# A change to a kernel

A Trainium2 kernel in raw Bass for eight cores. Each change is traced through the code before it is run; then its result is given, and at the end why.

## The inputs

From the reference program:

~~~python
D_MODEL = 1024
BATCH = 8
SEQ = 2048
DEPTH = 1
DEC_BATCH = 128
DEC_SEQ = 1
PAST_LEN = 16384
D_A = D_MODEL // 2
G_A = 4
GC_A = D_A // G_A
WINDOWS = (2, 4, 8, 16)
POOL_BUF = max(WINDOWS) - 1
D_B = D_MODEL // 2
G_B = 4
C_B = D_B // G_B
CHUNK = 128
D_IN = 2 * D_A + 3 * D_B + 2 * D_MODEL
EPS = 1e-6
def setup_inputs(seed: int = 0) -> dict:
    key = jax.random.key(seed)
    ks = jax.random.split(key, 24)
    f = jnp.float32
    nrm = lambda k, s, sc: jax.random.normal(k, s, f) * sc
    return {
        "x_prompt": nrm(ks[0], (BATCH, SEQ, D_MODEL), 1.0),
        "x_sample": nrm(ks[1], (DEC_BATCH, DEC_SEQ, D_MODEL), 1.0),
        "state_pool": nrm(ks[2], (DEPTH, DEC_BATCH, POOL_BUF, D_A), 0.6),
        "c_prompt": nrm(ks[3], (BATCH, D_MODEL), 1.0),
        "c_sample": nrm(ks[4], (DEC_BATCH, D_MODEL), 1.0),
        "w_ada": nrm(ks[5], (DEPTH, D_MODEL, 3 * D_MODEL), 0.5 * D_MODEL ** -0.5),
        "b_ada": nrm(ks[6], (DEPTH, 3 * D_MODEL), 0.02),
        "norm_gain": 1.0 + nrm(ks[7], (DEPTH, D_MODEL), 0.05),
        "w_in": nrm(ks[8], (DEPTH, D_MODEL, D_IN), D_MODEL ** -0.5),
        "pool_w": nrm(ks[9], (DEPTH, G_A, GC_A, GC_A), GC_A ** -0.5),
        "pool_b": nrm(ks[10], (DEPTH, G_A, GC_A), 0.02),
        "pool_scale": 1.0 + nrm(ks[11], (DEPTH, D_A), 0.1),
        "sgu_ln_g": 1.0 + nrm(ks[12], (DEPTH, D_B), 0.05),
        "sgu_ln_b": nrm(ks[13], (DEPTH, D_B), 0.02),
        "sgu_w": nrm(ks[14], (DEPTH, G_B, CHUNK, CHUNK), CHUNK ** -0.5),
        "sgu_b": 1.0 + nrm(ks[15], (DEPTH, G_B, CHUNK), 0.1),
        "w_branch_a": nrm(ks[16], (DEPTH, D_A, D_MODEL), D_A ** -0.5),
        "w_branch_b": nrm(ks[17], (DEPTH, D_B, D_MODEL), D_B ** -0.5),
        "w_out": nrm(ks[18], (DEPTH, D_MODEL, D_MODEL), D_MODEL ** -0.5),
        "final_gain": 1.0 + nrm(ks[19], (D_MODEL,), 0.05),
    }
~~~

## The kernel

This version passes the check below. Parts that the changes do not touch are left out, as marked.

~~~python
import numpy as np
import concourse.bass as bass
import concourse.mybir as mybir
from concourse.bass_utils import run_bass_kernel_spmd
F32, BF16 = mybir.dt.float32, mybir.dt.bfloat16
AF = mybir.ActivationFunctionType
ALU = mybir.AluOpType
D = 1024
T = 2048
NS = 16
DA = 512
DIN = 4608
PBUF = 15
EPS = 1e-6
WINDOWS = (2, 4, 8, 16)
C_A, C_GA, C_U, C_V, C_GB, C_MA, C_MB = 0, 512, 1024, 1536, 2048, 2560, 3584
NCOL = NS + T
PIECES = ((0, 414), (414, 828), (828, 1240), (1240, 1652), (1652, 2064))
PCOL = 414
SAMPLE = 16
K_SHIFT, K_SCALE, K_NG, K_PB, K_PSC, K_LNG, K_LNB, K_W00, K_INVC, K_ALL = 0, 8, 16, 24, 28, 32, 36, 40, 44, 108
NC_MOD, NC_GATE = 17, 33
SBUF_BASE = 16512
SBUF_LIMIT = 229344
O_HT = SBUF_BASE
O_XHI = O_HT + 8 * NCOL * 2
O_C = O_XHI + 8 * D * 4
O_UG = O_C + 8 * NCOL * 2
O_SGA = O_UG + 4 * NCOL * 2
O_RING = O_SGA + 4 * NCOL * 2
N_SLOT, SLOT = 7, 8192
O_CONST = O_RING + N_SLOT * SLOT
TEMP = 14464
O_TEMP = SBUF_LIMIT - TEMP
WEIGHTS = ("scale0", "scale1", "shift0", "shift1", "a", "v", "u", "gb", "ga",
           "ma0", "mb0", "bab0", "ma1", "mb1", "bab1", "gate0", "gate1", "out0", "out1")
class Count:
    def __init__(self):
        self.total, self.place = {}, {}
    def up(self, sem, key, by=1):
        self.total[sem] = self.total.get(sem, 0) + by
        self.place[sem, key] = self.total[sem]
        return by
    def at(self, sem, key):
        return self.place.get((sem, key), 1)
class Waits:
    def __init__(self, engine):
        self.engine, self.passed = engine, {}
    def wait_ge(self, sem, value):
        if self.passed.get(sem.name, 0) < value:
            self.engine.wait_ge(sem, value)
            self.passed[sem.name] = value
# ... lines 53 to 61 left out
    for half in range(2):
# ... lines 63 to 68 left out
def emit(count):
    nc = bass.Bass("TRN2", target_bir_lowering=False)
    def din(name, shape, dt=F32):
        return nc.dram_tensor(name, list(shape), dt, kind="ExternalInput").ap()
    def dout(name, shape, dt=F32):
        return nc.dram_tensor(name, list(shape), dt, kind="ExternalOutput").ap()
# ... lines 75 to 77 left out
    cT_l = din("cT_l", [128, 8 * NC_GATE])
# ... lines 79 to 92 left out
    k_ident = din("k_ident", [128, 128])
# ... lines 94 to 101 left out
    def sb(name, shape, dt, at):
        return nc.alloc_sbuf_tensor_at(name, list(shape), dt, offset=at)
    hT = sb("hT", [128, 8, NCOL], BF16, O_HT)
    ug = sb("ug", [128, 4, NCOL], BF16, O_UG)
    sga = sb("sga", [128, 4, NCOL], BF16, O_SGA)
    vn = sb("vn", [128, 16, 512], BF16, O_C)
    apool = sb("apool", [128, 4, NCOL], BF16, O_C + 16384)
    mergedT = sb("mergedT", [128, 8, NCOL], BF16, O_C)
    x_in = ([sb(f"xin{t}", [128, D], F32, O_UG + t * 4096) for t in range(4)]
            + [sb(f"xin{t}", [128, D], F32, O_SGA + (t - 4) * 4096) for t in range(4, 8)]
            + [sb(f"xhi{t}", [128, D], F32, O_XHI + (t - 8) * 4096) for t in range(8, 16)]
            + [sb("xins", [NS, D], F32, O_C + 8192)])
    x_out = ([sb(f"xlo{t}", [128, D], F32, O_HT + t * 4096) for t in range(8)] + x_in[8:16]
             + [sb("xouts", [NS, D], F32, O_SGA + 8192)])
    slot_of = {}
    for n, name in enumerate(WEIGHTS):
        at_ = O_RING + (n % N_SLOT) * SLOT
        if name.startswith("bab"):
            slot_of[name] = sb("w_" + name, [128, 2, 4, 512], BF16, at_)
        elif name[:-1] in ("scale", "shift"):
            slot_of[name] = sb("w_" + name, [128, 4, D], BF16, at_)
        else:
            slot_of[name] = sb("w_" + name, [128, 8, 512], BF16, at_)
    off = [O_CONST]
    def const(name, shape, dt):
        n = {F32: 4, BF16: 2}[dt]
        for d_ in shape[1:]:
            n *= d_
        here = off[0]
        off[0] += (n + 31) // 32 * 32
        assert off[0] <= O_TEMP, (name, off[0] - O_TEMP)
        return sb(name, shape, dt, here)
    ident_f = const("ident_f", [128, 128], F32)
# ... lines 135 to 139 left out
    small = const("small", [128, K_ALL], F32)
    pb2 = const("pb2", [128, 4], F32)
    s1 = const("s1", [128, 8, NC_MOD], F32)
    shift = const("shift", [128, 8, NC_MOD], F32)
    cT = const("cT", [128, 8, NC_GATE], BF16)
    aT = const("aT", [128, 4, 32], F32)
    psumT = const("psumT", [128, 4, NS], F32)
    negh = const("negh", [128, 1], F32)
# ... lines 148 to 150 left out
    xn = [sb(f"xn{i}", [128, D], BF16, (O_TEMP if i < 4 else O_UG) + i % 4 * 2048) for i in range(8)]
    xn_s = sb("xns", [NS, D], BF16, O_C + 12288)
    vg = [sb(f"vg{i}", [128, 512], F32, O_TEMP + 8192 + i * 2048) for i in range(3)]
    cT_f = sb("cTf", [128, 8, NC_GATE], F32, O_TEMP + 8192)
    h_mid = sb("hmid", [128, 8, NS], F32, O_TEMP + 8192 + 2048)
# ... lines 156 to 169 left out
    W_PT = 1040
# ... lines 171 to 180 left out
    banks = [nc.alloc_psum_tensor(f"pbk{i}", [128, 512], F32) for i in range(8)]
    S = {}
    def s(name):
        if name not in S:
            S[name] = nc.alloc_semaphore(name)
        return S[name]
    up, at = count.up, count.at
    w_ada_v = w_ada.rearrange("(k p) n -> p k n", p=128)
# ... lines 189 to 192 left out
    w_from = {"scale0": w_ada_v[:, 0:4, D:2 * D], "scale1": w_ada_v[:, 4:8, D:2 * D],
              "shift0": w_ada_v[:, 0:4, 0:D], "shift1": w_ada_v[:, 4:8, 0:D],
# ... lines 195 to 198 left out
        w_from[name] = w_in_v[:, :, col:col + 512]
    w_last = {"scale0": ("mod", "scale"), "scale1": ("mod", "scale"), "shift0": ("mod", "shift"), "shift1": ("mod", "shift"),
              "a": ("a", 3, 4), "v": ("v", SAMPLE), "u": ("u", 3, 4), "gb": ("gb", 3, 4), "ga": ("ga", 3, 4),
# ... lines 202 to 206 left out
    order = [("const", "first"), ("c",)]
    order += [("W", n) for n in ("scale0", "scale1", "shift0", "shift1", "a", "v")]
    for t in (0, 1, 2, 3, SAMPLE):
        order += [("X", t), ("root", t, t + 1), ("xn", t)]
    order += [("T", 0), ("T", "s"), ("mod", "scale"), ("mod", "shift"), ("E", 0), ("E", "s"), ("a", 0)]
    for b in range(4):
        if b == 3:
            order += [("a", 3), ("a", 4), ("const", "rest")]
        for i in range(4):
            t = 4 * b + i
            if b == 0:
                order += [("X", t + 4), ("root", t + 4, t + 5), ("xn", t + 4)]
                order += [("T", 1), ("E", 1)] if i == 3 else []
            order += [("v", t)]
            if b < 2 and i > 0:
                order += [("X", t + 7)]
            if t > 0:
                order += [("vn", t - 1)]
        if b < 2:
            n = 4 * b + 8
            order += [("X", n + 3), ("root", n, n + 4)] + [("xn", t) for t in range(n, n + 4)]
            order += [("a", b + 1), ("T", b + 2), ("E", b + 2)]
# ... lines 229 to 235 left out
    def next_step(wanted):
        return [steps.pop(0)] if wanted and steps else []
# ... lines 238 to 254 left out
    for half in range(2):
# ... lines 256 to 267 left out
    rows = {t: 128 for t in range(16)} | {SAMPLE: NS}
# ... lines 269 to 272 left out
    bank_of = {}
    def columns(t):
        return slice(0, NS) if t == SAMPLE else slice(NS + t * 128, NS + (t + 1) * 128)
    def last_block(p):
        return (PIECES[p][1] - 1 - NS) // 512
    def x_rows(t):
        return xs if t == SAMPLE else xp[t * 128:(t + 1) * 128, :]
    def pe_program(e):
# ... lines 281 to 283 left out
        def bank(key, sem, by):
            j = n_bank[0] % 8
            n_bank[0] += 1
            if held[j]:
                pe.wait_ge(s(held[j][0]), at(*held[j]))
            held[j], bank_of[key] = (sem, by), banks[j]
            return banks[j]
        def wait_weights(name):
            if name == "v":
                pe.wait_ge(s("d_v_low"), 16)
            pe.wait_ge(s("d_" + name), at("d_" + name, 1))
        def wait_h(b):
            for q in range(b + 1):
                pe.wait_ge(s("hD"), at("hD", (q, 5)))
                pe.wait_ge(s("hA"), at("hA", (q, 7)))
        def feature_major(key, name, j, p, sem, by):
            bk, (c0, c1), w = bank(key, sem, by), PIECES[p], slot_of[name]
            wait_weights(name)
            for k in range(8):
                ins = e.matmul(bk[:, 0:c1 - c0], w[:, k, j * 128:(j + 1) * 128], hT[:, k, c0:c1], start=k == 0, stop=k == 7)
            ins.then_inc(s("bank"), up("bank", key))
        for stage, *at_ in order:
            if stage == "T" and at_[0] == "s":
                bk = bank(("T", "s"), "hS", 0)
                pe.wait_ge(s("ident_b"), at("ident_b", 0))
                pe.wait_ge(s("xn"), at("xn", SAMPLE))
                o = bk[:, :].bitcast(BF16)
                for k in range(8):
                    ins = e.transpose(o[:, k * NS:(k + 1) * NS], xn_s[:, k * 128:(k + 1) * 128], ident_b[0:NS, 0:NS])
                ins.then_inc(s("xT"), up("xT", SAMPLE))
            elif stage == "T":
                b = at_[0]
                views = []
                for q in range(4):
                    bk = bank(("T", b, q), "hD" if q < 3 else "hA", (b, (1, 3, 5, 7)[q]))
                    views.append(bk[:, :].bitcast(BF16))
                pe.wait_ge(s("ident_b"), at("ident_b", 0))
                for i in range(4):
                    t = 4 * b + i
                    pe.wait_ge(s("xn"), at("xn", t))
                    for k in range(8):
                        c0 = (k % 2) * 512 + i * 128
                        ins = e.transpose(views[k // 2][:, c0:c0 + 128], xn[x_order.index(t) % 8][:, k * 128:(k + 1) * 128], ident_b[:, :])
                    ins.then_inc(s("xT"), up("xT", t))
            elif stage == "mod":
                which = at_[0]
                bk = bank(("mod", which), "s1" if which == "scale" else "shift", 0)
                pe.wait_ge(s("silu_c"), at("silu_c", 0))
                wait_weights(which + "0")
                wait_weights(which + "1")
                for n in range(8):
                    for k in range(8):
                        ins = e.matmul(bk[:, n * NC_MOD:(n + 1) * NC_MOD], slot_of[f"{which}{k // 4}"][:, k % 4, n * 128:(n + 1) * 128],
                                       cT[:, k, 0:NC_MOD], start=k == 0, stop=k == 7)
                ins.then_inc(s("bank"), up("bank", ("mod", which)))
            elif stage == "a":
                p = at_[0]
                wait_h(last_block(p))
                pe.wait_ge(s("hS"), at("hS", 0))
                for g in range(4):
                    feature_major(("a", g, p), "a", g, p, "a", (g, p))
            elif stage == "v":
                t = at_[0]
                P = rows[t]
# ... lines 348 to 350 left out
                bk = bank(("v", t), "vg", t)
# ... lines 352 to 354 left out
            elif stage == "tail":
# ... lines 356 to 368 left out
                pe.wait_ge(s("a"), at("a", (3, 4)))
# ... lines 370 to 451 left out
    def act_program(e):
        act = Waits(e)
        def full(key):
            act.wait_ge(s("bank"), at("bank", key))
            return bank_of[key]
        for t in (1, 3):
            e.dma_start(out=x_in[t][:, :], in_=x_rows(t)).then_inc(s(f"d_x{t}"), up(f"d_x{t}", 0, 16))
        for stage, *at_ in order:
# ... lines 460 to 462 left out
            elif stage == "X":
                t = at_[0]
                P = rows[t]
# ... lines 466 to 473 left out
                else:
                    out = xn_s
                e.activation(out[0:P, :], x_in[t][0:P, :], AF.Square, scale=D ** -0.5, accum_out=ss[0:P, t:t + 1]).then_inc(s("xx"), up("xx", t))
            elif stage == "E" and at_[0] != "s":
                b = at_[0]
                act.wait_ge(s("s1"), at("s1", 0))
                act.wait_ge(s("shift"), at("shift", 0))
                act.wait_ge(s("xT"), at("xT", 4 * b + 3))
                for k in (4, 6, 7):
                    view = bank_of["T", b, k // 2][:, :].bitcast(BF16)
                    e.activation(hT[:, k, NS + b * 512:NS + (b + 1) * 512], view[:, (k % 2) * 512:(k % 2 + 1) * 512], AF.Identity,
                                 bias=shift[:, k, 16:17], scale=s1[:, k, 16:17]).then_inc(s("hA"), up("hA", (b, k)))
            elif stage == "a":
                p = at_[0]
                c0, c1 = PIECES[p]
                for g in range(4):
                    bk = full(("a", g, p))
                    if p == 0:
                        e.activation(aT[:, g, 0:16], bk[:, 0:NS], AF.Copy)
                        e.activation(apool[:, g, NS:c1], bk[:, NS:c1], AF.Copy).then_inc(s("a"), up("a", (g, p)))
                    else:
                        if p == 4:
                            e.activation(aT[:, g, 16:32], bk[:, c1 - c0 - 16:c1 - c0], AF.Copy)
                        e.activation(apool[:, g, c0:c1], bk[:, 0:c1 - c0], AF.Copy).then_inc(s("a"), up("a", (g, p)))
# ... lines 498 to 540 left out
            elif stage == "out" and at_[0] != "rows":
                t = at_[0]
                P = rows[t]
# ... lines 544 to 547 left out
    def dve_program(e):
        dve = Waits(e)
        def full(key):
            dve.wait_ge(s("bank"), at("bank", key))
            return bank_of[key]
        def add(out, x, y):
            return e.scalar_tensor_tensor(out, x, 1.0, y, ALU.mult, ALU.add)
        def pool_step(g, half, i):
            w, L = WINDOWS[g], NS + half * 1024
            base = L - (w - (2 << (i - 1))) if i else 0
            if i:
                dve.wait_ge(s("p_step"), at("p_step", (g, half, i - 1)))
            if i <= g:
                far = 1 << i
                c0, dst = L - (w - 2 * far), pt[i % 2]
                if i == 0:
                    if (g, half) != pool_order[0]:
                        before = pool_order[pool_order.index((g, half)) - 1]
                        dve.wait_ge(s("pooled"), at("pooled", before))
                    new, old = apool[:, g, c0:L + 1024], apool[:, g, c0 - 1:L + 1023]
                else:
                    src = pt[(i - 1) % 2]
                    new, old = src[:, c0 - base:L + 1024 - base], src[:, c0 - far - base:L + 1024 - far - base]
                add(dst[:, 0:L + 1024 - c0], new, old).then_inc(s("p_step"), up("p_step", (g, half, i)))
                return
            src = pt[g % 2]
            if half == 0:
                e.tensor_tensor(src[:, 0:16], src[:, 0:16], small[:, K_INVC + g * 16:K_INVC + (g + 1) * 16], ALU.mult).then_inc(
                    s("p_first"), up("p_first", g))
                dve.wait_ge(s("p_first"), at("p_first", g))
            ins = e.scalar_tensor_tensor(apool[:, g, L:L + 1024], apool[:, g, L:L + 1024], -float(w), src[:, 0:1024], ALU.mult, ALU.add)
            if half == 0:
                dve.wait_ge(s("psum"), at("psum", 0))
                ins = e.scalar_tensor_tensor(apool[:, g, 0:NS], aT[:, g, 0:NS], 1.0 - w, psumT[:, g, :], ALU.mult, ALU.add)
            ins.then_inc(s("pooled"), up("pooled", (g, half)))
        for stage, *at_ in order:
# ... lines 584 to 587 left out
            elif stage == "xn":
                t = at_[0]
                P = rows[t]
                dve.wait_ge(s("rr"), at("rr", t))
                out = xn_s if t == SAMPLE else xn[x_order.index(t) % 8]
                e.tensor_scalar(out[0:P, :], x_in[t][0:P, :], rr[0:P, t:t + 1], None, ALU.mult).then_inc(s("xn"), up("xn", t))
            elif stage == "mod":
                bk = full(("mod", at_[0]))
                view = bk[:, 0:8 * NC_MOD].rearrange("p (k c) -> p k c", c=NC_MOD)
                dve.wait_ge(s("d_small"), 16)
                if at_[0] == "scale":
                    e.tensor_tensor(s1[:, :, :], view, small[:, K_SCALE:K_SCALE + 8].rearrange("p (k o) -> p k o", o=1).to_broadcast(
                        [128, 8, NC_MOD]), ALU.add).then_inc(s("scale"), up("scale", 0))
                    dve.wait_ge(s("scale"), at("scale", 0))
                    e.scalar_tensor_tensor(s1[:, :, :], s1[:, :, :], 1.0, small[:, K_NG:K_NG + 8].rearrange("p (k o) -> p k o", o=1).to_broadcast(
                        [128, 8, NC_MOD]), ALU.add, ALU.mult).then_inc(s("s1"), up("s1", 0))
                else:
                    e.tensor_tensor(shift[:, :, :], view, small[:, K_SHIFT:K_SHIFT + 8].rearrange("p (k o) -> p k o", o=1).to_broadcast(
                        [128, 8, NC_MOD]), ALU.add).then_inc(s("shift"), up("shift", 0))
            elif stage == "E" and at_[0] == "s":
                dve.wait_ge(s("xT"), at("xT", SAMPLE))
                view = bank_of["T", "s"][:, :].bitcast(BF16)[:, 0:8 * NS].rearrange("p (k c) -> p k c", c=NS)
                e.tensor_tensor(h_mid[:, :, :], view, s1[:, :, 0:NS], ALU.mult).then_inc(s("h_mid"), up("h_mid", 0))
                dve.wait_ge(s("h_mid"), at("h_mid", 0))
                e.tensor_tensor(hT[:, :, 0:NS], h_mid[:, :, :], shift[:, :, 0:NS], ALU.add).then_inc(s("hS"), up("hS", 0))
            elif stage == "E":
                b = at_[0]
                dve.wait_ge(s("s1"), at("s1", 0))
                dve.wait_ge(s("shift"), at("shift", 0))
                dve.wait_ge(s("xT"), at("xT", 4 * b + 3))
                for k in (0, 1, 2, 3, 5):
                    if k == 5:
                        dve.wait_ge(s("hA"), at("hA", (b, 4)))
                    view = bank_of["T", b, k // 2][:, :].bitcast(BF16)
                    e.tensor_scalar(hT[:, k, NS + b * 512:NS + (b + 1) * 512], view[:, (k % 2) * 512:(k % 2 + 1) * 512],
                                    s1[:, k, 16:17], shift[:, k, 16:17], ALU.mult, ALU.add).then_inc(s("hD"), up("hD", (b, k)))
# ... lines 624 to 647 left out
            elif stage == "vn":
# ... lines 649 to 653 left out
                out = vn_s[:, :] if t == SAMPLE else vn[:, t, :]
                e.tensor_scalar(out, g_, mean, inv, ALU.subtract, ALU.mult).then_inc(s("vn"), up("vn", t))
                if t >= 15:
                    dve.wait_ge(s("d_ln"), 32)
# ... lines 658 to 692 left out
            elif stage == "pool":
                g, half, i = at_
                dve.wait_ge(s("a"), at("a", (g, 4)))
# ... lines 696 to 750 left out
            elif stage == "fin":
                t = at_[0]
                P = rows[t]
# ... lines 754 to 757 left out
    def pool_program(e):
        pool = Waits(e)
        def root(inv, mean, P, sem, keys):
            e.tensor_scalar(inv, mean, EPS, 1.0, ALU.add, ALU.mult).then_inc(s("eps"), up("eps", (sem, keys[-1])))
            pool.wait_ge(s("eps"), at("eps", (sem, keys[-1])))
            ins = e.tensor_tensor(inv, inv, negh[0:P, :].to_broadcast([P, len(keys)]), ALU.pow)
            ins.then_inc(s(sem), up(sem, keys[-1]))
            for key in keys[:-1]:
                count.place[sem, key] = count.place[sem, keys[-1]]
        for stage, *at_ in order:
            if stage == "W":
                name = at_[0]
                n = WEIGHTS.index(name)
                if n >= N_SLOT:
                    before = WEIGHTS[n - N_SLOT]
                    pool.wait_ge(s("bank"), at("bank", w_last[before]))
                if name.startswith("bab"):
                    c0 = 512 * int(name[3])
                    e.dma_start(out=slot_of[name][:, 0, :, :], in_=w_ba_v[:, :, c0:c0 + 512]).then_inc(s("d_" + name), up("d_" + name, 0, 16))
                    e.dma_start(out=slot_of[name][:, 1, :, :], in_=w_bb_v[:, :, c0:c0 + 512]).then_inc(s("d_" + name), up("d_" + name, 1, 16))
                elif name == "v":
                    e.dma_start(out=slot_of[name][:, 0:4, :], in_=w_from[name][:, 0:4, :]).then_inc(s("d_v_low"), up("d_v_low", 1, 16))
                    e.dma_start(out=slot_of[name][:, 4:8, :], in_=w_from[name][:, 4:8, :]).then_inc(s("d_v"), up("d_v", 1, 16))
                    e.memset(negh[:, :], -0.5).then_inc(s("negh"), up("negh", 0))
                    pool.wait_ge(s("negh"), at("negh", 0))
                else:
                    e.dma_start(out=slot_of[name][:, :, :], in_=w_from[name]).then_inc(s("d_" + name), up("d_" + name, 1, 16))
            elif stage == "root":
                t0, t1 = at_
                pool.wait_ge(s("xx"), at("xx", t1 - 1))
                root(rr[0:rows[t0], t0:t1], ss[0:rows[t0], t0:t1], rows[t0], "rr", list(range(t0, t1)))
            elif stage == "v":
# ... lines 790 to 813 left out
    def sp_program(e):
        sp = Waits(e)
        e.dma_start(out=cT_f[:, :, :], in_=cT_l.rearrange("p (k c) -> p k c", c=NC_GATE)).then_inc(s("d_c"), up("d_c", 0, 16))
        e.dma_start(out=ident_f[:, :], in_=k_ident).then_inc(s("d_ident"), up("d_ident", 0, 16))
        for stage, *at_ in order:
            if stage == "X":
                t = at_[0]
                if t == 4:
                    sp.wait_ge(s("d_v_low"), 16)
                if t not in (1, 3):
                    e.dma_start(out=x_in[t][0:rows[t], :], in_=x_rows(t)).then_inc(s(f"d_x{t}"), up(f"d_x{t}", 0, 16))
                if t == SAMPLE:
                    e.dma_start(out=small[:, :], in_=small_l).then_inc(s("d_small"), up("d_small", 0, 16))
            elif stage == "const" and at_[0] == "load":
                sp.wait_ge(s("xn"), at("xn", 3))
# ... lines 829 to 883 left out
def build():
    count = Count()
    emit(count)
    count.total = {}
    return emit(count)
# ... lines 889 to 895 left out
    small = np.concatenate([
        b_ada[0].T, b_ada[1].T, f(inp["norm_gain"]).reshape(8, 128).T, f(inp["pool_b"])[0].T,
        f(inp["pool_scale"]).reshape(4, 128).T, f(inp["sgu_ln_g"]).reshape(4, 128).T, f(inp["sgu_ln_b"]).reshape(4, 128).T,
        np.broadcast_to(sgu_w[:, 0, 0], (128, 4)), np.broadcast_to(invcw, (128, 64))], axis=1)
# ... lines 900 to 929 left out
_NC = None
def kernel(**inputs):
    global _NC
    if _NC is None:
        _NC = build()
# ... lines 935 to 945 left out
~~~

## The check

Each version is built for the chip and then run in the instruction-level simulator with its race detector on. The run must end, and the outputs must be finite and agree with the reference within bounds. A version can fail by a data race, a semaphore race, a deadlock, NaN or inf, wrong values, a read of memory that it has not written, or a refusal by the build. The simulator fills memory that was never written with NaN and refuses most reads of bytes that still belong to an earlier tile.

## Change 1, to the kernel above

~~~diff
--- before.py
+++ after.py
@@ -32,7 +32,7 @@
 O_CONST = O_RING + N_SLOT * SLOT
 TEMP = 14464
 O_TEMP = SBUF_LIMIT - TEMP
-WEIGHTS = ("scale0", "scale1", "shift0", "shift1", "a", "v", "u", "gb", "ga",
+WEIGHTS = ("scale0", "scale1", "a", "shift0", "shift1", "v", "u", "gb", "ga",
            "ma0", "mb0", "bab0", "ma1", "mb1", "bab1", "gate0", "gate1", "out0", "out1")
 class Count:
     def __init__(self):
@@ -110,7 +110,7 @@
     x_in = ([sb(f"xin{t}", [128, D], F32, O_UG + t * 4096) for t in range(4)]
             + [sb(f"xin{t}", [128, D], F32, O_SGA + (t - 4) * 4096) for t in range(4, 8)]
             + [sb(f"xhi{t}", [128, D], F32, O_XHI + (t - 8) * 4096) for t in range(8, 16)]
-            + [sb("xins", [NS, D], F32, O_C + 8192)])
+            + [sb("xins", [NS, D], F32, O_TEMP + 8192)])
     x_out = ([sb(f"xlo{t}", [128, D], F32, O_HT + t * 4096) for t in range(8)] + x_in[8:16]
              + [sb("xouts", [NS, D], F32, O_SGA + 8192)])
     slot_of = {}
@@ -118,8 +118,6 @@
         at_ = O_RING + (n % N_SLOT) * SLOT
         if name.startswith("bab"):
             slot_of[name] = sb("w_" + name, [128, 2, 4, 512], BF16, at_)
-        elif name[:-1] in ("scale", "shift"):
-            slot_of[name] = sb("w_" + name, [128, 4, D], BF16, at_)
         else:
             slot_of[name] = sb("w_" + name, [128, 8, 512], BF16, at_)
     off = [O_CONST]
@@ -139,20 +137,25 @@
     Dg = const("Dg", [NS, 4, NS], BF16)
     small = const("small", [128, K_ALL], F32)
     pb2 = const("pb2", [128, 4], F32)
+    hs17 = const("hs17", [128, 8, NC_MOD], BF16)
     s1 = const("s1", [128, 8, NC_MOD], F32)
     shift = const("shift", [128, 8, NC_MOD], F32)
     cT = const("cT", [128, 8, NC_GATE], BF16)
     aT = const("aT", [128, 4, 32], F32)
+    beta = const("beta", [128, 4], F32)
     psumT = const("psumT", [128, 4, NS], F32)
     negh = const("negh", [128, 1], F32)
     ss, rr, rstd, ss2, r2 = [const(n, [128, 17], F32) for n in ("ss", "rr", "rstd", "ss2", "r2")]
     mv = const("mv", [128, 17, 2], F32)
     st6 = [const(f"st6{i}", [128, 6], F32) for i in range(3)]
     xn = [sb(f"xn{i}", [128, D], BF16, (O_TEMP if i < 4 else O_UG) + i % 4 * 2048) for i in range(8)]
-    xn_s = sb("xns", [NS, D], BF16, O_C + 12288)
+    xn_s = sb("xns", [NS, D], BF16, O_RING + 5 * SLOT)
+    wa_f = sb("wa_f", [128, 8, 512], F32, O_C)
+    wa_s = sb("wa_s", [128, 8, 512], BF16, O_RING + 6 * SLOT)
     vg = [sb(f"vg{i}", [128, 512], F32, O_TEMP + 8192 + i * 2048) for i in range(3)]
-    cT_f = sb("cTf", [128, 8, NC_GATE], F32, O_TEMP + 8192)
-    h_mid = sb("hmid", [128, 8, NS], F32, O_TEMP + 8192 + 2048)
+    cT_f = sb("cTf", [128, 8, NC_GATE], F32, O_TEMP + 12288)
+    xsT = sb("xsT", [128, 8, NS], BF16, O_TEMP + 13856)
+    h_mid = sb("hmid", [128, 8, NS], F32, O_TEMP + 13344)
     stg_pw = sb("stg_pw", [128, 512], F32, O_UG + 8192)
     stg_psc = sb("stg_psc", [128, 512], F32, O_UG + 10240)
     stg_sw = sb("stg_sw", [128, 4, 128], F32, O_UG + 12288)
@@ -190,42 +193,39 @@
     w_out_v = w_out.rearrange("(k p) n -> p k n", p=128)
     w_ba_v = w_ba.rearrange("(k p) n -> p k n", p=128)
     w_bb_v = w_bb.rearrange("(k p) n -> p k n", p=128)
-    w_from = {"scale0": w_ada_v[:, 0:4, D:2 * D], "scale1": w_ada_v[:, 4:8, D:2 * D],
-              "shift0": w_ada_v[:, 0:4, 0:D], "shift1": w_ada_v[:, 4:8, 0:D],
+    w_from = {"scale0": w_ada_v[:, :, D:D + 512], "scale1": w_ada_v[:, :, D + 512:2 * D],
+              "shift0": w_ada_v[:, :, 0:512], "shift1": w_ada_v[:, :, 512:D],
               "gate0": w_ada_v[:, :, 2 * D:2 * D + 512], "gate1": w_ada_v[:, :, 2 * D + 512:3 * D],
               "out0": w_out_v[:, :, 0:512], "out1": w_out_v[:, :, 512:D]}
     for name, col in (("a", C_A), ("v", C_V), ("u", C_U), ("gb", C_GB), ("ga", C_GA), ("ma0", C_MA), ("ma1", C_MA + 512),
                       ("mb0", C_MB), ("mb1", C_MB + 512)):
         w_from[name] = w_in_v[:, :, col:col + 512]
-    w_last = {"scale0": ("mod", "scale"), "scale1": ("mod", "scale"), "shift0": ("mod", "shift"), "shift1": ("mod", "shift"),
-              "a": ("a", 3, 4), "v": ("v", SAMPLE), "u": ("u", 3, 4), "gb": ("gb", 3, 4), "ga": ("ga", 3, 4),
+    w_last = {"scale0": ("mod", "scale", 0), "scale1": ("mod", "scale", 1), "shift0": ("mod", "shift", 0),
+              "shift1": ("mod", "shift", 1), "a": ("a", 3, 3), "v": ("v", SAMPLE), "u": ("u", 3, 4), "gb": ("gb", 3, 4), "ga": ("ga", 3, 4),
               "ma0": ("ma", 3, 4), "mb0": ("mb", 3, 4), "bab0": ("bb", 3, 4), "ma1": ("ma", 7, 4), "mb1": ("mb", 7, 4)}
     between = {(7, 0): [("gate", "rows")], (4, 1): [("gate", "spread"), ("gated w", "load", 0)], (6, 1): [("out", "rows")],
                (4, 2): [("gated w", 0)], (5, 2): [("gated w", 1)], (6, 2): [("gated w", 2)],
                (7, 2): [("gated w", 3), ("gated w", "load", 1)], (6, 3): [("gated w", 4)], (7, 3): [("gated w", 5)],
                (4, 4): [("gated w", 6)], (5, 4): [("gated w", 7)]}
-    order = [("const", "first"), ("c",)]
-    order += [("W", n) for n in ("scale0", "scale1", "shift0", "shift1", "a", "v")]
+    order = [("const", "first"), ("c",), ("W", "scale0"), ("W", "scale1"), ("const", "negh")]
     for t in (0, 1, 2, 3, SAMPLE):
         order += [("X", t), ("root", t, t + 1), ("xn", t)]
-    order += [("T", 0), ("T", "s"), ("mod", "scale"), ("mod", "shift"), ("E", 0), ("E", "s"), ("a", 0)]
+    order += [("T", 0), ("T", "s"), ("E", 0), ("E", "s"), ("mod", "scale", 0), ("wa", 0), ("mod", "scale", 1), ("wa", 1)]
+    for b in range(4):
+        if b < 3:
+            n = 4 * b + 4
+            order += [("X", n), ("X", n + 1), ("root", n, n + 2), ("xn", n), ("xn", n + 1), ("a", 0, b), ("X", n + 2), ("a", 1, b),
+                      ("X", n + 3), ("root", n + 2, n + 4), ("xn", n + 2), ("xn", n + 3), ("a", 2, b)]
+            order += [("a", 3, 0), ("T", 1), ("E", 1), ("wa", "s")] if b == 0 else [("T", b + 1), ("E", b + 1), ("a", 3, b)]
+            order += [("W", "shift0"), ("W", "shift1"), ("W", "v")] if b == 1 else []
+        else:
+            order += [("a", g, b) for g in range(4)]
+    order += [("mod", "shift", 0), ("mod", "shift", 1), ("R", 0), ("R", "s"), ("R", 1), ("a", "s"), ("R", 2), ("R", 3)]
     for b in range(4):
         if b == 3:
-            order += [("a", 3), ("a", 4), ("const", "rest")]
-        for i in range(4):
-            t = 4 * b + i
-            if b == 0:
-                order += [("X", t + 4), ("root", t + 4, t + 5), ("xn", t + 4)]
-                order += [("T", 1), ("E", 1)] if i == 3 else []
-            order += [("v", t)]
-            if b < 2 and i > 0:
-                order += [("X", t + 7)]
-            if t > 0:
-                order += [("vn", t - 1)]
-        if b < 2:
-            n = 4 * b + 8
-            order += [("X", n + 3), ("root", n, n + 4)] + [("xn", t) for t in range(n, n + 4)]
-            order += [("a", b + 1), ("T", b + 2), ("E", b + 2)]
+            order += [("const", "rest")]
+        for t in range(4 * b, 4 * b + 4):
+            order += [("v", t)] + ([("vn", t - 1)] if t > 0 else [])
         if b == 0:
             order += [("const", "load")]
         order += [("W", ("u", "gb", "ga", "ma0")[b])]
@@ -294,8 +294,8 @@
             pe.wait_ge(s("d_" + name), at("d_" + name, 1))
         def wait_h(b):
             for q in range(b + 1):
-                pe.wait_ge(s("hD"), at("hD", (q, 5)))
-                pe.wait_ge(s("hA"), at("hA", (q, 7)))
+                pe.wait_ge(s("rD"), at("rD", (q, 5)))
+                pe.wait_ge(s("rA"), at("rA", (q, 7)))
         def feature_major(key, name, j, p, sem, by):
             bk, (c0, c1), w = bank(key, sem, by), PIECES[p], slot_of[name]
             wait_weights(name)
@@ -304,7 +304,7 @@
             ins.then_inc(s("bank"), up("bank", key))
         for stage, *at_ in order:
             if stage == "T" and at_[0] == "s":
-                bk = bank(("T", "s"), "hS", 0)
+                bk = bank(("T", "s"), "xsT", 0)
                 pe.wait_ge(s("ident_b"), at("ident_b", 0))
                 pe.wait_ge(s("xn"), at("xn", SAMPLE))
                 o = bk[:, :].bitcast(BF16)
@@ -315,8 +315,7 @@
                 b = at_[0]
                 views = []
                 for q in range(4):
-                    bk = bank(("T", b, q), "hD" if q < 3 else "hA", (b, (1, 3, 5, 7)[q]))
-                    views.append(bk[:, :].bitcast(BF16))
+                    views.append(bank(("T", b, q), "xh", (b, q))[:, :].bitcast(BF16))
                 pe.wait_ge(s("ident_b"), at("ident_b", 0))
                 for i in range(4):
                     t = 4 * b + i
@@ -326,28 +325,41 @@
                         ins = e.transpose(views[k // 2][:, c0:c0 + 128], xn[x_order.index(t) % 8][:, k * 128:(k + 1) * 128], ident_b[:, :])
                     ins.then_inc(s("xT"), up("xT", t))
             elif stage == "mod":
-                which = at_[0]
-                bk = bank(("mod", which), "s1" if which == "scale" else "shift", 0)
+                which, half = at_
+                bk = bank(("mod", which, half), "s1" if which == "scale" else "shift", half)
                 pe.wait_ge(s("silu_c"), at("silu_c", 0))
-                wait_weights(which + "0")
-                wait_weights(which + "1")
-                for n in range(8):
+                wait_weights(f"{which}{half}")
+                for n in range(4):
                     for k in range(8):
-                        ins = e.matmul(bk[:, n * NC_MOD:(n + 1) * NC_MOD], slot_of[f"{which}{k // 4}"][:, k % 4, n * 128:(n + 1) * 128],
+                        ins = e.matmul(bk[:, n * NC_MOD:(n + 1) * NC_MOD], slot_of[f"{which}{half}"][:, k, n * 128:(n + 1) * 128],
                                        cT[:, k, 0:NC_MOD], start=k == 0, stop=k == 7)
-                ins.then_inc(s("bank"), up("bank", ("mod", which)))
+                ins.then_inc(s("bank"), up("bank", ("mod", which, half)))
+            elif stage == "a" and at_[0] == "s":
+                bk = bank(("a", "s"), "aT", 0)
+                pe.wait_ge(s("wa_s"), at("wa_s", 1))
+                pe.wait_ge(s("hs17"), at("hs17", 1))
+                for g in range(4):
+                    for k in range(8):
+                        ins = e.matmul(bk[:, g * NC_MOD:(g + 1) * NC_MOD], wa_s[:, k, g * 128:(g + 1) * 128], hs17[:, k, :],
+                                       start=k == 0, stop=k == 7)
+                ins.then_inc(s("bank"), up("bank", ("a", "s")))
             elif stage == "a":
-                p = at_[0]
-                wait_h(last_block(p))
-                pe.wait_ge(s("hS"), at("hS", 0))
-                for g in range(4):
-                    feature_major(("a", g, p), "a", g, p, "a", (g, p))
+                g, b = at_
+                bk = bank(("a", g, b), "a", (g, b))
+                for k in range(8):
+                    pe.wait_ge(s("xh"), at("xh", (b, k // 2)))
+                    pe.wait_ge(s("waD" if k % 2 == 0 else "waA"), at("waD" if k % 2 == 0 else "waA", k))
+                    ins = e.matmul(bk[:, :], slot_of["a"][:, k, g * 128:(g + 1) * 128], hT[:, k, NS + b * 512:NS + (b + 1) * 512],
+                                   start=k == 0, stop=k == 7)
+                ins.then_inc(s("bank"), up("bank", ("a", g, b)))
             elif stage == "v":
                 t = at_[0]
                 P = rows[t]
                 wait_weights("v")
                 if t < SAMPLE:
                     wait_h(t // 4)
+                else:
+                    pe.wait_ge(s("hS"), at("hS", 0))
                 bk = bank(("v", t), "vg", t)
                 for k in range(8):
                     ins = e.matmul(bk[0:P, :], hT[:, k, columns(t)], slot_of["v"][:, k, :], start=k == 0, stop=k == 7)
@@ -366,7 +378,7 @@
                                        sel_sb[:, (h * 4 + g) * NS:(h * 4 + g + 1) * NS], start=h == 0, stop=h == 1)
                 ins.then_inc(s("bank"), up("bank", "prefix"))
                 bk = bank("aT", "a_rows", 0)
-                pe.wait_ge(s("a"), at("a", (3, 4)))
+                pe.wait_ge(s("aT"), at("aT", 0))
                 for g in range(4):
                     ins = e.transpose(bk[0:32, g * 128:(g + 1) * 128], aT[:, g, :], ident_f[:, :])
                 ins.then_inc(s("bank"), up("bank", "aT"))
@@ -454,8 +466,6 @@
         def full(key):
             act.wait_ge(s("bank"), at("bank", key))
             return bank_of[key]
-        for t in (1, 3):
-            e.dma_start(out=x_in[t][:, :], in_=x_rows(t)).then_inc(s(f"d_x{t}"), up(f"d_x{t}", 0, 16))
         for stage, *at_ in order:
             if stage == "c":
                 act.wait_ge(s("d_c"), 16)
@@ -474,27 +484,26 @@
                 else:
                     out = xn_s
                 e.activation(out[0:P, :], x_in[t][0:P, :], AF.Square, scale=D ** -0.5, accum_out=ss[0:P, t:t + 1]).then_inc(s("xx"), up("xx", t))
-            elif stage == "E" and at_[0] != "s":
+            elif stage == "wa" and at_[0] != "s":
+                half = at_[0]
+                act.wait_ge(s(f"d_wa{half}"), 16)
+                act.wait_ge(s("s1"), at("s1", half))
+                for k in (4 * half + 1, 4 * half + 3):
+                    e.activation(slot_of["a"][:, k, :], wa_f[:, k, :], AF.Copy, scale=s1[:, k, 16:17]).then_inc(s("waA"), up("waA", k))
+            elif stage == "R" and at_[0] != "s":
                 b = at_[0]
-                act.wait_ge(s("s1"), at("s1", 0))
-                act.wait_ge(s("shift"), at("shift", 0))
-                act.wait_ge(s("xT"), at("xT", 4 * b + 3))
-                for k in (4, 6, 7):
-                    view = bank_of["T", b, k // 2][:, :].bitcast(BF16)
-                    e.activation(hT[:, k, NS + b * 512:NS + (b + 1) * 512], view[:, (k % 2) * 512:(k % 2 + 1) * 512], AF.Identity,
-                                 bias=shift[:, k, 16:17], scale=s1[:, k, 16:17]).then_inc(s("hA"), up("hA", (b, k)))
-            elif stage == "a":
-                p = at_[0]
-                c0, c1 = PIECES[p]
-                for g in range(4):
-                    bk = full(("a", g, p))
-                    if p == 0:
-                        e.activation(aT[:, g, 0:16], bk[:, 0:NS], AF.Copy)
-                        e.activation(apool[:, g, NS:c1], bk[:, NS:c1], AF.Copy).then_inc(s("a"), up("a", (g, p)))
-                    else:
-                        if p == 4:
-                            e.activation(aT[:, g, 16:32], bk[:, c1 - c0 - 16:c1 - c0], AF.Copy)
-                        e.activation(apool[:, g, c0:c1], bk[:, 0:c1 - c0], AF.Copy).then_inc(s("a"), up("a", (g, p)))
+                here = slice(NS + b * 512, NS + (b + 1) * 512)
+                act.wait_ge(s("bank"), at("bank", ("a", 3, b)))
+                for k in (3, 6, 7):
+                    act.wait_ge(s("shift"), at("shift", k // 4))
+                    e.activation(hT[:, k, here], hT[:, k, here], AF.Identity, bias=shift[:, k, 16:17], scale=s1[:, k, 16:17]).then_inc(
+                        s("rA"), up("rA", (b, k)))
+            elif stage == "a" and at_[0] != "s":
+                g, b = at_
+                bk = full(("a", g, b))
+                if b == 3:
+                    e.activation(aT[:, g, 16:32], bk[:, 496:512], AF.Copy)
+                e.activation(apool[:, g, NS + b * 512:NS + (b + 1) * 512], bk[:, :], AF.Copy).then_inc(s("a"), up("a", (g, b)))
             elif stage == "v":
                 t = at_[0]
                 P, n = rows[t], v_order.index(t)
@@ -578,6 +587,7 @@
             ins = e.scalar_tensor_tensor(apool[:, g, L:L + 1024], apool[:, g, L:L + 1024], -float(w), src[:, 0:1024], ALU.mult, ALU.add)
             if half == 0:
                 dve.wait_ge(s("psum"), at("psum", 0))
+                dve.wait_ge(s("aT"), at("aT", 0))
                 ins = e.scalar_tensor_tensor(apool[:, g, 0:NS], aT[:, g, 0:NS], 1.0 - w, psumT[:, g, :], ALU.mult, ALU.add)
             ins.then_inc(s("pooled"), up("pooled", (g, half)))
         for stage, *at_ in order:
@@ -592,35 +602,61 @@
                 out = xn_s if t == SAMPLE else xn[x_order.index(t) % 8]
                 e.tensor_scalar(out[0:P, :], x_in[t][0:P, :], rr[0:P, t:t + 1], None, ALU.mult).then_inc(s("xn"), up("xn", t))
             elif stage == "mod":
-                bk = full(("mod", at_[0]))
-                view = bk[:, 0:8 * NC_MOD].rearrange("p (k c) -> p k c", c=NC_MOD)
+                which, half = at_
+                bk = full(("mod", which, half))
+                ks = slice(4 * half, 4 * half + 4)
+                view = bk[:, 0:4 * NC_MOD].rearrange("p (k c) -> p k c", c=NC_MOD)
+                bias = (K_SCALE if which == "scale" else K_SHIFT) + 4 * half
+                wide = lambda c: small[:, c:c + 4].rearrange("p (k o) -> p k o", o=1).to_broadcast([128, 4, NC_MOD])
                 dve.wait_ge(s("d_small"), 16)
-                if at_[0] == "scale":
-                    e.tensor_tensor(s1[:, :, :], view, small[:, K_SCALE:K_SCALE + 8].rearrange("p (k o) -> p k o", o=1).to_broadcast(
-                        [128, 8, NC_MOD]), ALU.add).then_inc(s("scale"), up("scale", 0))
-                    dve.wait_ge(s("scale"), at("scale", 0))
-                    e.scalar_tensor_tensor(s1[:, :, :], s1[:, :, :], 1.0, small[:, K_NG:K_NG + 8].rearrange("p (k o) -> p k o", o=1).to_broadcast(
-                        [128, 8, NC_MOD]), ALU.add, ALU.mult).then_inc(s("s1"), up("s1", 0))
+                if which == "scale":
+                    e.tensor_tensor(s1[:, ks, :], view, wide(bias), ALU.add).then_inc(s("scale"), up("scale", half))
+                    dve.wait_ge(s("scale"), at("scale", half))
+                    e.scalar_tensor_tensor(s1[:, ks, :], s1[:, ks, :], 1.0, wide(K_NG + 4 * half), ALU.add, ALU.mult).then_inc(
+                        s("s1"), up("s1", half))
                 else:
-                    e.tensor_tensor(shift[:, :, :], view, small[:, K_SHIFT:K_SHIFT + 8].rearrange("p (k o) -> p k o", o=1).to_broadcast(
-                        [128, 8, NC_MOD]), ALU.add).then_inc(s("shift"), up("shift", 0))
+                    e.tensor_tensor(shift[:, ks, :], view, wide(bias), ALU.add).then_inc(s("shift"), up("shift", half))
+            elif stage == "wa" and at_[0] != "s":
+                half = at_[0]
+                dve.wait_ge(s(f"d_wa{half}"), 16)
+                dve.wait_ge(s("s1"), at("s1", half))
+                for k in (4 * half, 4 * half + 2):
+                    e.tensor_scalar(slot_of["a"][:, k, :], wa_f[:, k, :], s1[:, k, 16:17], None, ALU.mult).then_inc(s("waD"), up("waD", k))
             elif stage == "E" and at_[0] == "s":
                 dve.wait_ge(s("xT"), at("xT", SAMPLE))
                 view = bank_of["T", "s"][:, :].bitcast(BF16)[:, 0:8 * NS].rearrange("p (k c) -> p k c", c=NS)
-                e.tensor_tensor(h_mid[:, :, :], view, s1[:, :, 0:NS], ALU.mult).then_inc(s("h_mid"), up("h_mid", 0))
+                e.tensor_copy(xsT[:, :, :], view).then_inc(s("xsT"), up("xsT", 0))
+            elif stage == "R" and at_[0] == "s":
+                dve.wait_ge(s("shift"), at("shift", 1))
+                dve.wait_ge(s("xsT"), at("xsT", 0))
+                e.tensor_tensor(h_mid[:, :, :], xsT[:, :, :], s1[:, :, 0:NS], ALU.mult).then_inc(s("h_mid"), up("h_mid", 0))
+                e.tensor_copy(hs17[:, :, NS:NC_MOD], shift[:, :, NS:NC_MOD]).then_inc(s("hs17"), up("hs17", 0))
                 dve.wait_ge(s("h_mid"), at("h_mid", 0))
+                e.tensor_tensor(hs17[:, :, 0:NS], h_mid[:, :, :], shift[:, :, 0:NS], ALU.add).then_inc(s("hs17"), up("hs17", 1))
                 e.tensor_tensor(hT[:, :, 0:NS], h_mid[:, :, :], shift[:, :, 0:NS], ALU.add).then_inc(s("hS"), up("hS", 0))
             elif stage == "E":
                 b = at_[0]
-                dve.wait_ge(s("s1"), at("s1", 0))
-                dve.wait_ge(s("shift"), at("shift", 0))
                 dve.wait_ge(s("xT"), at("xT", 4 * b + 3))
-                for k in (0, 1, 2, 3, 5):
-                    if k == 5:
-                        dve.wait_ge(s("hA"), at("hA", (b, 4)))
-                    view = bank_of["T", b, k // 2][:, :].bitcast(BF16)
-                    e.tensor_scalar(hT[:, k, NS + b * 512:NS + (b + 1) * 512], view[:, (k % 2) * 512:(k % 2 + 1) * 512],
-                                    s1[:, k, 16:17], shift[:, k, 16:17], ALU.mult, ALU.add).then_inc(s("hD"), up("hD", (b, k)))
+                for q in range(4):
+                    view = bank_of["T", b, q][:, :].bitcast(BF16).rearrange("p (k c) -> p k c", c=512)
+                    e.tensor_copy(hT[:, 2 * q:2 * q + 2, NS + b * 512:NS + (b + 1) * 512], view).then_inc(s("xh"), up("xh", (b, q)))
+            elif stage == "R":
+                b = at_[0]
+                here = slice(NS + b * 512, NS + (b + 1) * 512)
+                dve.wait_ge(s("bank"), at("bank", ("a", 3, b)))
+                for k in (0, 1, 2, 4, 5):
+                    dve.wait_ge(s("shift"), at("shift", k // 4))
+                    e.tensor_scalar(hT[:, k, here], hT[:, k, here], s1[:, k, 16:17], shift[:, k, 16:17], ALU.mult, ALU.add).then_inc(
+                        s("rD"), up("rD", (b, k)))
+            elif stage == "a" and at_[0] == "s":
+                bk = full(("a", "s"))
+                view = bk[:, 0:4 * NC_MOD].rearrange("p (g c) -> p g c", c=NC_MOD)
+                dve.wait_ge(s("a"), at("a", (3, 3)))
+                e.tensor_copy(aT[:, :, 0:NS], view[:, :, 0:NS])
+                e.tensor_copy(beta[:, :], view[:, :, NS]).then_inc(s("beta"), up("beta", 0))
+                dve.wait_ge(s("beta"), at("beta", 0))
+                e.tensor_tensor(aT[:, :, 16:32], aT[:, :, 16:32], beta[:, :].rearrange("p (g o) -> p g o", o=1).to_broadcast([128, 4, 16]),
+                                ALU.add).then_inc(s("aT"), up("aT", 0))
             elif stage == "const" and at_[0] == "rest":
                 dve.wait_ge(s("d_sw"), 32)
                 e.tensor_tensor(stg_sw[:, :, :], stg_sw[:, :, :], stg_tril[:, :, :].to_broadcast([128, 4, 128]), ALU.mult).then_inc(
@@ -651,6 +687,9 @@
                 g_, mean, inv = vg[n % 3][0:P, :], mv[0:P, t, 0:1], rstd[0:P, t:t + 1]
                 dve.wait_ge(s("mv"), at("mv", t))
                 dve.wait_ge(s("rstd"), at("rstd", t))
+                if t == 0:
+                    dve.wait_ge(s("waA"), at("waA", 7))
+                    dve.wait_ge(s("wa_s"), at("wa_s", 1))
                 out = vn_s[:, :] if t == SAMPLE else vn[:, t, :]
                 e.tensor_scalar(out, g_, mean, inv, ALU.subtract, ALU.mult).then_inc(s("vn"), up("vn", t))
                 if t >= 15:
@@ -692,7 +731,7 @@
                                        ALU.mult, ALU.mult).then_inc(s("us"), up("us", (g, b)))
             elif stage == "pool":
                 g, half, i = at_
-                dve.wait_ge(s("a"), at("a", (g, 4)))
+                dve.wait_ge(s("a"), at("a", (g, 3)))
                 dve.wait_ge(s("d_nv"), 32)
                 pool_step(g, half, i)
             elif stage == "ga":
@@ -768,7 +807,11 @@
             if stage == "W":
                 name = at_[0]
                 n = WEIGHTS.index(name)
-                if n >= N_SLOT:
+                if name == "v":
+                    pool.wait_ge(s("xT"), at("xT", SAMPLE))
+                elif name == "u":
+                    pool.wait_ge(s("bank"), at("bank", ("a", "s")))
+                elif n >= N_SLOT:
                     before = WEIGHTS[n - N_SLOT]
                     pool.wait_ge(s("bank"), at("bank", w_last[before]))
                 if name.startswith("bab"):
@@ -778,10 +821,16 @@
                 elif name == "v":
                     e.dma_start(out=slot_of[name][:, 0:4, :], in_=w_from[name][:, 0:4, :]).then_inc(s("d_v_low"), up("d_v_low", 1, 16))
                     e.dma_start(out=slot_of[name][:, 4:8, :], in_=w_from[name][:, 4:8, :]).then_inc(s("d_v"), up("d_v", 1, 16))
-                    e.memset(negh[:, :], -0.5).then_inc(s("negh"), up("negh", 0))
-                    pool.wait_ge(s("negh"), at("negh", 0))
                 else:
                     e.dma_start(out=slot_of[name][:, :, :], in_=w_from[name]).then_inc(s("d_" + name), up("d_" + name, 1, 16))
+            elif stage == "const" and at_[0] == "negh":
+                e.memset(negh[:, :], -0.5).then_inc(s("negh"), up("negh", 0))
+                pool.wait_ge(s("negh"), at("negh", 0))
+            elif stage == "wa" and at_[0] == "s":
+                for half in range(2):
+                    pool.wait_ge(s(f"d_wa{half}"), 16)
+                    ks = slice(4 * half, 4 * half + 4)
+                    e.tensor_copy(wa_s[:, ks, :], wa_f[:, ks, :]).then_inc(s("wa_s"), up("wa_s", half))
             elif stage == "root":
                 t0, t1 = at_
                 pool.wait_ge(s("xx"), at("xx", t1 - 1))
@@ -813,18 +862,21 @@
                 root(r2[0:rows[t], t:t + 1], ss2[0:rows[t], t:t + 1], rows[t], "r2", [t])
     def sp_program(e):
         sp = Waits(e)
-        e.dma_start(out=cT_f[:, :, :], in_=cT_l.rearrange("p (k c) -> p k c", c=NC_GATE)).then_inc(s("d_c"), up("d_c", 0, 16))
-        e.dma_start(out=ident_f[:, :], in_=k_ident).then_inc(s("d_ident"), up("d_ident", 0, 16))
         for stage, *at_ in order:
             if stage == "X":
                 t = at_[0]
-                if t == 4:
-                    sp.wait_ge(s("d_v_low"), 16)
-                if t not in (1, 3):
-                    e.dma_start(out=x_in[t][0:rows[t], :], in_=x_rows(t)).then_inc(s(f"d_x{t}"), up(f"d_x{t}", 0, 16))
-                if t == SAMPLE:
+                e.dma_start(out=x_in[t][0:rows[t], :], in_=x_rows(t)).then_inc(s(f"d_x{t}"), up(f"d_x{t}", 0, 16))
+                if t == 0:
+                    e.dma_start(out=ident_f[:, :], in_=k_ident).then_inc(s("d_ident"), up("d_ident", 0, 16))
+                elif t == 1:
+                    e.dma_start(out=cT_f[:, :, :], in_=cT_l.rearrange("p (k c) -> p k c", c=NC_GATE)).then_inc(s("d_c"), up("d_c", 0, 16))
+                elif t == SAMPLE:
                     e.dma_start(out=small[:, :], in_=small_l).then_inc(s("d_small"), up("d_small", 0, 16))
+                    for half in range(2):
+                        ks = slice(4 * half, 4 * half + 4)
+                        e.dma_start(out=wa_f[:, ks, :], in_=w_from["a"][:, ks, :]).then_inc(s(f"d_wa{half}"), up(f"d_wa{half}", 0, 16))
             elif stage == "const" and at_[0] == "load":
+                sp.wait_ge(s("d_v"), at("d_v", 1))
                 sp.wait_ge(s("xn"), at("xn", 3))
                 e.dma_start(out=stg_sw[:, :, :], in_=swt_l.rearrange("p (g t) -> p g t", t=128)).then_inc(s("d_sw"), up("d_sw", 0, 16))
                 e.dma_start(out=stg_tril[:, :, :], in_=k_tril.rearrange("p (o t) -> p o t", o=1)).then_inc(s("d_sw"), up("d_sw", 1, 16))
~~~

### Trace

1. Hunks in the diff's order.
- `WEIGHTS`: "a" moves to slot 2, shift0/shift1 to slots 3 and 4; v stays in slot 5 and u in slot 6.
- `xins` moves to O_TEMP + 8192, and scale/shift tiles become [128,8,512].
- New `hs17`, `beta`, `wa_f` (O_C), `wa_s` (slot 6), `xsT`; moved `xn_s` (slot 5), `cT_f`, `h_mid`.
- `w_from`, `w_last` and `order`: mod in halves, "a" per 512 columns, new stages wa, R and ("a","s").
- PE: `wait_h` on rD/rA, T held by xh, new mod, a and ("a","s"), hS waited only at v SAMPLE, tail on aT.
- ACT: two DMAs removed; wa and R added; a rewritten.
- DVE: mod, wa, E, R, ("a","s"), vn waits, the pool wait.
- Pool: W waits, negh, wa "s". SP: X loads, `wa_f` loads, the d_v wait.

2. Addresses. O_HT = 16512, O_XHI = 49536, O_C = 82304, O_UG = 115328, O_SGA = 131840, O_RING = 148352, O_CONST = 205696, O_TEMP = 214880. `wa_f` takes 8·512·4 = 16384 bytes, O_C to O_C+16384, which is exactly `vn`; `apool` starts at the end of it. The constants grow by 288 + 32 = 320 bytes. Some constants are in left-out lines, so that total cannot be formed.

3. The temp area, as offsets from O_TEMP: xn0-3 0..8192, `xins` 8192..12288, `cT_f` 12288..13344, `h_mid` 13344..13856, `xsT` 13856..14112. These are mutually disjoint. vg0 is 8192..10240, vg1 10240..12288 and vg2 12288..14336, so vg0 and vg1 lie over `xins` and vg2 over `cT_f`, `h_mid` and `xsT`. Each overlap needs an order; steps 8 and 9 take up those of `xins`, `xsT` and `h_mid`.

4. Ring slots. Does the v load overwrite `xn_s` early? `pool.wait_ge(s("xT"), at("xT", SAMPLE))` follows its last reader. Does u overwrite `wa_s`? Pool waits for bank ("a","s"), whose matmuls are the only readers. gb and ga wait for mod scale 0 and 1, ma0 for ("a",3,3), mb0 and bab0 for mod shift 0 and 1. Each is the last PE use of its slot.

5. PE banks by hand: T0 0-3, T s 4, mod scale 5 and 6, a(0..3,0) 7,0,1,2, T1 3-6, a(0..2,1) 7,0,1, T2 2-5, a(3,1) 6, a(0..2,2) 7,0,1, T3 2-5, a(3,2) 6, a(0..3,3) 7,0,1,2, mod shift 3 and 4, ("a","s") 5, v0 6, v1 7, v2 0. Each waits for its previous holder: T1 for xh(0,3), xsT, s1(0), s1(1); a(0,1) for a(0,0); v2 for a(1,3). Each holder's consumer comes earlier in its own engine's order, so no cycle appears. The s1 count is the second operation of mod, after the PSUM read.

6. The fold. `slot_of["a"]` gets k = 0,2,4,6 from DVE and 1,3,5,7 from ACT; PE waits waD or waA per k, with counts 1..4 each. Prompt a now lacks `beta`. In the pool the window sum minus w times a cancels a constant, provided the left-out INVC table is w over count in the first 16 columns. The `aT` tail gets `beta` back under `aT`. The sample columns come from raw `wa_s` with `hs17`. PE waits hs17 at 2, after both its writes.

7. In-place R. DVE writes k 0,1,2,4,5 and ACT 3,6,7 after bank a(3,b), the last "a" reader of block b on PE; the ACT read of DVE-written `hT` is ordered through xh and that bank. v(t) waits rD(q,5) and rA(q,7), the last of each list. vn over `wa_f`: the t == 0 waits on waA(7) and wa_s(1) cover ACT and Pool, and DVE's own reads come before its `h_mid` operation, whose count DVE waits for in ("R","s"). ACT Square and DVE xn on `xn_s` are chained through xx and rr.

8. Is vg0 or vg1 written while `xins` is still read? Its DVE reader increments xn, PE waits it at T s, and ACT's vg write follows a later bank increment. Ordered. `xsT` is read by the `h_mid` operation; DVE waits h_mid before hs17's second write, and PE waits that before ("a","s"). Ordered too.

9. Is vg2 written while `h_mid` is still read? DVE in ("R","s") issues two readers of `h_mid`: the one that ends in hs17 count 2, then `e.tensor_tensor(hT[:, :, 0:NS], h_mid[:, :, :], shift[:, :, 0:NS], ALU.add).then_inc(s("hS"), ...)`. ACT writes vg2 in v with n = 2, which is t = 2 if `v_order` follows the order list. ACT needs bank ("v",2). PE before v2: ("a","s") waits hs17 at 2, which precedes the hS operation; v0..v2 wait `wait_h(0)`, that is rD(0,5) and rA(0,7), and DVE's R 0 stands before ("R","s").

10. Any other edge into v2? Its bank 0 is held by a(1,3), an ACT increment; v0 and v1 are held by a(3,2) and a(0,3), also ACT. Weights come from Pool. ACT's R stages wait only bank and shift, both earlier than hS. The removed "a" code had `pe.wait_ge(s("hS"), at("hS", 0))`, which ordered the former overlap of `h_mid` with vg1; now PE waits hS only under `else`, for SAMPLE. rD(1,5), which would cover it, is first waited at v4. ACT's v stage is partly left out; reuse of a three-slot ring gives n = 2 no reason to wait for DVE, but an unseen wait could close it.

11. How likely is a real overlap? The hS operation follows hs17 directly on DVE's queue and is tiny, while PE runs ("a","s") and v0..v2 first. In time the read nearly surely ends first, so values stay right; but no semaphore orders the two accesses. The Trainium skill states that engines synchronise only through semaphores, so this is an unordered read-write pair on bytes 13344..13856 of the temp area.

12. Remaining places. u at p = 0 reads the sample columns of `hT`; its order after v SAMPLE is left out. PE's tail and DVE's sample pool step wait `aT`. `sp.wait_ge(s("d_v"), ...)` rests on Pool's W v, with no loop back to SP's loads. The E copy reads one 2 KiB bank per q, Pool copies SBUF only, and `wa_f` is loaded without a cast from SP; each is legal.

13. Weighing. Deadlock, values and ring reuse close on printed lines. The one open pair is DVE's hS read of `h_mid` against ACT's first write of vg2, on every schedule without a semaphore path in the printed code. A detector that follows semaphore order should report it as a data race. What could spare the version is an unseen ACT wait or a detector that looks only at real overlap.

Verdict before the run: it fails with a data race (chance of passing: 37 in 100).

### Result

The version passed the check. It also gave the right result on a Trainium2 chip.

## Why change 1 passed

A near version deadlocked:

~~~text
DeadlockException: Deadlock detected!
simulate(): machine quiescent with 5 timeline(s) still parked — deadlock:
  Core 0: PE waits for DVE, DVE waits for PE.
  Core 0: PE is stuck at I-327 (EventSemaphore, just after kernel.py:351): hS (Sem110) is 0 and must be >= 1. DVE I-3615 (TensorTensor, kernel.py:632) would add 1, but comes 42 instructions after I-3573, where DVE is stuck.
  Core 0: DVE is stuck at I-3573 (EventSemaphore, just before kernel.py:638): xT (Sem102) is 5 and must be >= 9. PE I-338 (Matmult, kernel.py:324) would add 1, but comes 11 instructions after I-327, where PE is stuck; 11 more instructions would add to it.
[cut]
~~~

From that version to this one (the hunks that bear on the fault; one other is left out):

~~~diff
--- before.py
+++ after.py
@@ -155,4 +155,5 @@
     vg = [sb(f"vg{i}", [128, 512], F32, O_TEMP + 8192 + i * 2048) for i in range(3)]
     cT_f = sb("cTf", [128, 8, NC_GATE], F32, O_TEMP + 12288)
+    xsT = sb("xsT", [128, 8, NS], BF16, O_TEMP + 13856)
     h_mid = sb("hmid", [128, 8, NS], F32, O_TEMP + 13344)
     stg_pw = sb("stg_pw", [128, 512], F32, O_UG + 8192)
@@ -210,5 +211,5 @@
     for t in (0, 1, 2, 3, SAMPLE):
         order += [("X", t), ("root", t, t + 1), ("xn", t)]
-    order += [("T", 0), ("T", "s"), ("E", 0), ("mod", "scale", 0), ("wa", 0), ("mod", "scale", 1), ("wa", 1)]
+    order += [("T", 0), ("T", "s"), ("E", 0), ("E", "s"), ("mod", "scale", 0), ("wa", 0), ("mod", "scale", 1), ("wa", 1)]
     for b in range(4):
         if b < 3:
@@ -220,5 +221,5 @@
         else:
             order += [("a", g, b) for g in range(4)]
-    order += [("mod", "shift", 0), ("mod", "shift", 1), ("R", 0), ("E", "s"), ("R", 1), ("a", "s"), ("R", 2), ("R", 3)]
+    order += [("mod", "shift", 0), ("mod", "shift", 1), ("R", 0), ("R", "s"), ("R", 1), ("a", "s"), ("R", 2), ("R", 3)]
     for b in range(4):
         if b == 3:
@@ -304,5 +305,5 @@
         for stage, *at_ in order:
             if stage == "T" and at_[0] == "s":
-                bk = bank(("T", "s"), "hS", 0)
+                bk = bank(("T", "s"), "xsT", 0)
                 pe.wait_ge(s("ident_b"), at("ident_b", 0))
                 pe.wait_ge(s("xn"), at("xn", SAMPLE))
@@ -624,7 +625,10 @@
             elif stage == "E" and at_[0] == "s":
                 dve.wait_ge(s("xT"), at("xT", SAMPLE))
+                view = bank_of["T", "s"][:, :].bitcast(BF16)[:, 0:8 * NS].rearrange("p (k c) -> p k c", c=NS)
+                e.tensor_copy(xsT[:, :, :], view).then_inc(s("xsT"), up("xsT", 0))
+            elif stage == "R" and at_[0] == "s":
                 dve.wait_ge(s("shift"), at("shift", 1))
-                view = bank_of["T", "s"][:, :].bitcast(BF16)[:, 0:8 * NS].rearrange("p (k c) -> p k c", c=NS)
-                e.tensor_tensor(h_mid[:, :, :], view, s1[:, :, 0:NS], ALU.mult).then_inc(s("h_mid"), up("h_mid", 0))
+                dve.wait_ge(s("xsT"), at("xsT", 0))
+                e.tensor_tensor(h_mid[:, :, :], xsT[:, :, :], s1[:, :, 0:NS], ALU.mult).then_inc(s("h_mid"), up("h_mid", 0))
                 e.tensor_copy(hs17[:, :, NS:NC_MOD], shift[:, :, NS:NC_MOD]).then_inc(s("hs17"), up("hs17", 0))
                 dve.wait_ge(s("h_mid"), at("h_mid", 0))
~~~

The near version breaks at the PSUM bank of ("T","s"), and this version mends that. Eight banks rotate: T 0 takes 0-3, ("T","s") 4, mod scale 5 and 6, block 0's four "a" groups 7, 0, 1, 2, so T 1 takes 3-6 and must wait for bank 4's reader.

In the near version that bank's release was `hS`, which the last operation of the reading stage raises (the PSUM read itself raises `h_mid`), and that stage, `("E", "s")`, stood after `("R", 0)`. DVE meets `("E", 1)` first and waits for xT at 9 (tiles 0-3, SAMPLE, tiles 4-7). The message fits: PE stands at hS 0; DVE stands at xT 5, 42 instructions before the hS increment; the next xT increment is 11 instructions past PE's wait.

Here `bk = bank(("T", "s"), "xsT", 0)` makes T 1's reuse of bank 4 wait only for `e.tensor_copy(xsT[:, :, :], view)`, which follows `("E", 0)` and needs only xT of T 0 and SAMPLE. `("R", "s")` then reads SBUF, whose 256 bytes at 13856..14112 stay until `hs17` releases PE. The rule, from the code and the message: a bank's release must precede, in its engine's order, any wait on work behind that bank's reuse.

The last `h_mid` read against vg2 has no printed ordering edge; the pass does not say what covers it.

The trace in hindsight. Step 13 went wrong as a forecast, and step 11 claimed too much: it says flatly that no semaphore orders the two accesses, where step 10 had left an unseen ACT wait open. Step 10 found that PE waits hS only under `else`, for SAMPLE, and that no printed wait puts the final `h_mid` read before vg2's write. That reading of the printed lines stands. What was not established is the other end: `P, n = rows[t], v_order.index(t)` fixes neither that t == 2 writes vg2 nor what that write waits for. Step 13 nevertheless turned a missing edge in the printed part into a forecast of a race. Step 11's timing guess was no ordering argument in either direction, and whether the pass came from an edge or from the schedule is not shown.

Step 5 was right, and its "xsT" is the deciding holder, yet it passed over it in one clause. Comparing `("E", "s")` before `("mod", "scale", 0)` with `("R", "s")` after the shift stages would have shown why the copy to `xsT` exists. The recounted banks, offsets and ring slots agree with the trace.

To carry over. When a stage is split so that its result comes later, check that each PSUM bank's releasing read stays ahead, in its engine's order, of every wait on work that reuses the bank; copying to SBUF first can do that.
